# A change to a kernel

A Trainium2 kernel in raw Bass. Each change is traced through the code before it is run; then its result is given, and at the end why.

## The inputs

From the reference program:

~~~python
D_MODEL = 2048
BATCH = 1
SEQ = 256
DEPTH = 1
CHUNK = 64
EPS = 1e-6
POOL_WIDTH = 1024
POOL_WINDOWS = (2, 4, 8, 16)
N_POOL_GROUPS = 4
POOL_GROUP = POOL_WIDTH // N_POOL_GROUPS
N_Q_HEADS = 16
N_KV_HEADS = 4
HEAD_DIM = 64
ATTN_WIDTH = N_Q_HEADS * HEAD_DIM
KV_WIDTH = N_KV_HEADS * HEAD_DIM
WINDOW = 128
WINDOW_CHUNKS = WINDOW // CHUNK
CONV_WIDTH = 1024
CONV_KERNEL = 31
N_BRANCHES = 3
IN_SPLITS = (POOL_WIDTH, POOL_WIDTH, ATTN_WIDTH, KV_WIDTH, KV_WIDTH, ATTN_WIDTH,
             CONV_WIDTH, CONV_WIDTH, CONV_WIDTH, N_BRANCHES * D_MODEL)
IN_WIDTH = 2 * POOL_WIDTH + 2 * ATTN_WIDTH + 2 * KV_WIDTH + 3 * CONV_WIDTH + N_BRANCHES * D_MODEL
kernel_name = "hybrid_pool_swa_conformer_parallel"
_drawn_inputs = setup_inputs
def setup_inputs(seed: int = 0) -> dict:
    key = jax.random.key(seed)
    ks = jax.random.split(key, 20)
    f32 = jnp.float32
    def nrm(k, shape, scale):
        return jax.random.normal(k, shape, f32) * scale
    L, D = DEPTH, D_MODEL
    return {
        "x": nrm(ks[0], (BATCH, SEQ, D), 1.0),
        "c": nrm(ks[1], (BATCH, D), 1.0),
        "norm_g": 1.0 + nrm(ks[2], (L, D), 0.05),
        "w_ada": nrm(ks[3], (L, D, 3 * D), 0.5 * D ** -0.5),
        "b_ada": nrm(ks[4], (L, 3 * D), 0.01),
        "w_in": nrm(ks[5], (L, D, IN_WIDTH), D ** -0.5),
        "pool_w": nrm(ks[6], (L, N_POOL_GROUPS, POOL_GROUP, POOL_GROUP), POOL_GROUP ** -0.5),
        "pool_scale": 1.0 + nrm(ks[7], (L, POOL_WIDTH), 0.1),
        "attn_sink": nrm(ks[8], (L, N_Q_HEADS), 1.0),
        "conv_dw": nrm(ks[9], (L, CONV_KERNEL, CONV_WIDTH), CONV_KERNEL ** -0.5),
        "conv_dw_b": nrm(ks[10], (L, CONV_WIDTH), 0.01),
        "conv_ln_g": 1.0 + nrm(ks[11], (L, CONV_WIDTH), 0.05),
        "conv_ln_b": nrm(ks[12], (L, CONV_WIDTH), 0.01),
        "conv_pw": nrm(ks[13], (L, CONV_WIDTH, CONV_WIDTH), CONV_WIDTH ** -0.5),
        "w_branch_pool": nrm(ks[14], (L, POOL_WIDTH, D), POOL_WIDTH ** -0.5),
        "w_branch_attn": nrm(ks[15], (L, ATTN_WIDTH, D), ATTN_WIDTH ** -0.5),
        "w_branch_conv": nrm(ks[16], (L, CONV_WIDTH, D), CONV_WIDTH ** -0.5),
        "w_out": nrm(ks[17], (L, D, D), D ** -0.5),
        "final_g": 1.0 + nrm(ks[18], (D,), 0.05),
    }
def setup_inputs(seed=0):
    import zlib
    import numpy as np
    out = dict(_drawn_inputs(seed))
    spreads = {}
    factors = {'norm_g': 6.072,
     'b_ada': 8.0,
     'pool_scale': 5.814,
     'attn_sink': 8.0,
     'conv_dw_b': 64.0,
     'conv_ln_g': 49.522,
     'conv_ln_b': 200.0}
    for name, (base, spread) in spreads.items():
        noise = np.random.default_rng([zlib.crc32(name.encode()), seed]).standard_normal(out[name].shape)
        drawn = base * np.exp(spread * noise) if base else spread * noise
        out[name] = __import__('jax').numpy.asarray(drawn.astype(out[name].dtype))
    for name, factor in factors.items():
        out[name] = (out[name] * factor).astype(out[name].dtype)
    return out
~~~

## The kernel

This version passes the check below. Parts that the changes do not touch are left out, as marked.

~~~python
import concourse.bass as bass
from concourse import mybir
from contextlib import ExitStack
P = 128
D_MODEL, SEQ = 2048, 256
TH = SEQ // P
KT = D_MODEL // P
COLS = 512
PK = 4
RING = 4
EPS = 1e-6
BRANCH = 1024
BT = BRANCH // P
# ... lines 14 to 17 left out
WINDOWS = (2, 4, 8, 16)
PAD = 16
# ... lines 20 to 73 left out
def shifts(g):
    return sum(load[0] == "shift" for load in LOADS[:g + 1])
def raws(g):
    return g + 1 - shifts(g)
# ... lines 78 to 84 stand in the diff
    ALU = mybir.AluOpType
    ACT = mybir.ActivationFunctionType
    AX = mybir.AxisListType.X
    SHARE = 1280
    base = 16512
    KB = 1024
    def at(name, shape, dt, offset):
        return nc.alloc_sbuf_tensor_at(name, shape, dt, offset=base + offset)
    act_h = at("act_h", [P, KT, SEQ], F32R, 0)
# ... lines 94 to 96 left out
    raw = [at(f"raw{s}", [P, PK, COLS], F32, offset * KB) for s, offset in enumerate((96, 104, 112, 120, 128, 184))]
# ... lines 98 to 104 left out
    part = {name: at(f"part_{name}", [P, TH, COLS], F32, offset * KB)
            for name, offset in (("a1", 192), ("b1", 196), ("u0", 160), ("u1", 164), ("zp0", 140))}
    vec_rows = at("vec_rows", [P, P], F32, 192 * KB)
    tap_rows = at("tap_rows", [P, BRANCH], F32, 193 * KB)
    conv_slots = at("conv_slots", [P, BT + 2, SLOT], F32, 128 * KB)
    conv_low = at("conv_low", [P, BT + 2, SLOT], F32R, 128 * KB)
    conv_acc = conv_slots[:, 0:BT, 0:SEQ]
    ln_rstd = at("ln_rstd", [P, SEQ], F32, 140 * KB)
    ln_newton = at("ln_newton", [P, SEQ], F32, 141 * KB)
    squares = at("squares", [P, BT, SEQ], F32, 176 * KB)
    c_h = at("c_h", [P, BT, SEQ], F32R, 176 * KB)
    c_l = conv_low[:, 0:BT, 0:SEQ]
    glu_a = [at("glu_a0", [P, TH, COLS], F32, 184 * KB), part["a1"]]
    glu_b = at("glu_b", [P, TH, COLS], F32, 188 * KB)
# ... lines 119 to 127 stand in the diff
    probs_t = at("probs_t", [P, 2, COLS], F32, 156 * KB)
    zs_attn = at("zs_attn", [P, BT, SEQ], F32, 176 * KB)
    z_tok = at("z_tok", [P, TH, COLS], F32, 192 * KB)
# ... lines 131 to 137 stand in the diff
    y_l = at("y_l", [P, BT, SEQ], F32R, 152 * KB)
    merged = at("merged", [P, TH, D_MODEL], F32, 160 * KB)
    gate_sig = [at("gate_sig0", [P, TH, COLS], F32, 184 * KB), at("gate_sig1", [P, TH, COLS], F32, 188 * KB)]
    zs_conv = [at("zs_conv0", [P, TH, COLS], F32, 192 * KB), at("zs_conv1", [P, TH, COLS], F32, 196 * KB)]
# ... lines 142 to 148 left out
    taps = at("taps", [P, TAPS * BT], F32, 201 * KB + 384)
# ... lines 150 to 156 left out
    inv_count = at("inv_count", [P, 4, PAD], F32, 201 * KB + 4992)
# ... lines 158 to 176 left out
    with ctx:
# ... lines 178 to 182 left out
        pa = bank("side_a", [P, 2 * COLS])
        pb = bank("side_b", [P, 2 * COLS])
        pa_tok = pa[:, :].rearrange("p (h c) -> p h c", h=TH)
        pb_tok = pb[:, :].rearrange("p (h c) -> p h c", h=TH)
# ... lines 187 to 205 left out
        part_silu = sem("part_silu")
# ... lines 207 to 219 left out
        pool_mm, pool_z_used = sem("pool_mm"), sem("pool_z_used")
# ... lines 221 to 225 left out
        y_t, y_high, y_ready = sem("y_transposed"), sem("y_high"), sem("y_ready")
        merged_ready = sem("merged_ready")
        blocks_ready, blocks_stored = sem("blocks_ready"), sem("blocks_stored")
        turned = {name: sem(f"turned_{name}") for name in TURNS}
# ... lines 230 to 246 left out
        for j in range(2):
            SOURCE[f"u{j}"] = (w_in, COL_POOL_U + COLS * j)
            SOURCE[f"q{j}"] = (w_in, COL_Q + COLS * j)
            SOURCE[f"zp{j}"] = (w_in, COL_POOL_Z + COLS * j)
# ... lines 251 to 258 left out
        def freed(name):
            return acc_free[NUM[name] % 2], NUM[name] // 2 + 1
        def sums_of(name):
            return acc[NUM[name] % 2] if name in NUM else pa_tok
        PARTS = WIDTH - STAY
        part_banks = [pa[:, 0:COLS], pa[:, COLS:2 * COLS], pb[:, COLS:2 * COLS]]
        def part_turn(m, h):
            return 2 * (PARTS * (m // WIDTH) + m % WIDTH - STAY) + h
        def scale_columns(q):
            return pb[:, 1:1 + PK] if q else pb[:, COLS:COLS + PK]
# ... lines 269 to 272 left out
        def unit_pair(u):
            return u // 4
        def unit_heads(u):
# ... lines 276 to 281 stand in the diff
        def _(sp):
            sp.dma_start(c_in, a["c"][0].rearrange("(p k) -> p k", k=KT)).then_inc(c_loaded, 16)
            for g, (kind, q, i) in enumerate(LOADS):
# ... lines 285 to 319 left out
        def _(pool):
# ... lines 321 to 334 left out
            nc.gpsimd.iota(inv_count[:, 3, :], pattern=[[1, PAD]], base=1, channel_multiplier=0,
# ... lines 336 to 343 left out
            pool.dma_start(pool_w[:, :, :, :], a["pool_w"][0].rearrange("g (k p) n -> p g k n", p=P)
                           ).then_inc(pool_w_loaded, 16)
            nc.gpsimd.memset(conv_slots[:, 2:BT + 2, 0:TAPS - 1], 0.0)
            nc.gpsimd.memset(pool_in[:, :, 0:PAD], 0.0).then_inc(pads_ready, 1)
            def store_blocks(name):
                pool.wait_ge(blocks_ready, TURNS.index(name) + 1)
                for a_ in range(4):
                    pool.dma_start(scratch[name].rearrange("j b n a i -> j (b n) a i")[:, :, a_, :],
                                   blocks[name][QUAD * a_:QUAD * (a_ + 1), :, :, :, :].rearrange("j b t h i -> j (b t h) i")
                                   ).then_inc(blocks_stored, 16)
                pool.wait_ge(blocks_stored, 16 * 4 * (TURNS.index(name) + 1))
            def load_turned(name, dst):
                pool.dma_start(dst.rearrange("p t s -> p (t s)"), scratch[name].rearrange("j b n a i -> b j (n a i)")
                               ).then_inc(turned[name], 16)
            def load_rows(name, dst):
                for t in range(4):
                    pool.dma_start(dst[:, t, :], scratch[name].rearrange("j b (t h) a i -> t b j (h a i)", t=4)[t]
                                   ).then_inc(turned[name], 16)
            store_blocks("glu0")
            load_rows("glu0", conv_slots[:, 2:6, TAPS - 1:SLOT])
            store_blocks("u0")
            load_rows("u0", pool_in[:, 0:4, PAD:PAD + SEQ])
            store_blocks("u1")
# ... lines 367 to 374 stand in the diff
            load_turned("q0", q_chan[:, 0, :, :])
            store_blocks("q1")
            load_turned("q1", q_chan[:, 1, :, :])
            store_blocks("z1")
            load_turned("z1", zs_attn[:, 4:8, :])
# ... lines 380 to 386 stand in the diff
        def _(act):
            def split(m):
                if m < M_END:
# ... lines 390 to 399 left out
                    if m in HALVED:
                        nc.scalar.activation(wh[:, m % RING, low, :], raw[SLOT_OF[g]][:, low, :], ACT.Copy
                                             ).then_inc(half_high, 1)
                        act.wait_ge(loaded[SLOT_OF[g]], landed(g))
                        nc.scalar.activation(wh[:, m % RING, rest, :], raw[SLOT_OF[g]][:, rest, :], ACT.Copy
                                             ).then_inc(high_done, 1)
                        return
                    nc.scalar.activation(wh[:, m % RING], raw[SLOT_OF[g]][:, :, :], ACT.Copy).then_inc(high_done, 1)
            def evacuate(name, dst, func):
                act.wait_ge(used, END[name])
                nc.scalar.activation(dst, sums_of(name)[:, :, :], func).then_inc(acc_free[NUM[name] % 2], 1)
# ... lines 411 to 418 stand in the diff
                act.wait_ge(x_loaded[h], 16)
                if h:
                    act.wait_ge(x_squared, h)
# ... lines 422 to 425 left out
            for b in range(4):
                spread(x_chan[:, 4 * b:4 * b + 4, :], x_side(b), x_t, b + 1, x_copied)
            def copy_shift(q):
                spread(shift_rows[:, :], pb[:, 0:COLS], shift_done, 4 * (q + 1), shift_copied)
            def first_split_tile(t):
                act.wait_ge(first_loaded, 16)
                nc.scalar.activation(wh[:, 0, t, :], raw[SLOT_OF[load_of(0)]][:, t, :], ACT.Copy).then_inc(first_high, 1)
            def first_split_rest():
# ... lines 434 to 436 left out
                nc.scalar.activation(wh[:, 0, tiles, :], raw[SLOT_OF[g]][:, tiles, :], ACT.Copy).then_inc(high_done, 1)
            def modulate_tile(t):
                act.wait_ge(first_products, 1)
                act.wait_ge(mod_ready, 1)
                nc.scalar.activation(act_h[:, t, :], h_tmp[:, t, :], ACT.Identity, bias=mod_shift[:, t:t + 1]
                                     ).then_inc(h_high, 1)
            def modulate_second():
                act.wait_ge(mod_ready, 2)
                act.wait_ge(h_ready, PK)
                for t in range(PK):
                    last = nc.scalar.activation(act_h[:, PK + t, :], x_chan[:, PK + t, :], ACT.Identity,
                                                scale=mod_scale[:, t:t + 1], bias=mod_shift[:, t:t + 1])
                last.then_inc(h_high, PK)
            def modulate(q):
                act.wait_ge(mod_ready, q + 1)
                act.wait_ge(h_ready, PK * q)
                for t in range(PK):
                    last = nc.scalar.activation(h_tmp[:, t, :], x_chan[:, PK * q + t, :], ACT.Identity,
                                                scale=mod_scale[:, t:t + 1], bias=mod_shift[:, t:t + 1])
                last.then_inc(h_full, 1)
                act.wait_ge(h_full, q - 1)
                nc.scalar.activation(act_h[:, PK * q:PK * q + PK, :], h_tmp[:, :, :], ACT.Copy).then_inc(h_high, PK)
# ... lines 459 to 503 left out
            def copy_probs(u):
                width = COLS * (u % 2 + 1)
                act.wait_ge(probs_td, u + 1)
                nc.scalar.activation(probs_t[:, :, :].rearrange("p k c -> p (k c)")[:, 0:width],
                                     pb[:, 0:width], ACT.Copy).then_inc(probs_copied, 1)
            def take_heads(name, dst, func):
                act.wait_ge(used, END[name])
                for h in range(TH):
                    last = nc.scalar.activation(
                        dst[:, h, :].rearrange("p (g k d) -> p k g d", k=2, g=GROUP),
                        sums_of(name)[:, h, :].rearrange("p (k g d) -> p k g d", k=2, g=GROUP), func)
                last.then_inc(acc_free[NUM[name] % 2], 1)
            def attention_high(p):
                act.wait_ge(attn_ready, 4 * (p + 1))
                act.wait_ge(scores_done, UNITS)
                nc.scalar.activation(y_h[:, 4 * p:4 * p + 4, :], zs_attn[:, 4 * p:4 * p + 4, :], ACT.Copy
                                     ).then_inc(y_high, 1)
# ... lines 521 to 524 left out
            def square_result(j, h, ready):
# ... lines 526 to 528 left out
                res = out_tmp[:, h, :] if j == 3 else x_res[:, h, bass.ts(j, COLS)]
                nc.scalar.activation(square_dump, res, ACT.Square,
                                     accum_out=out_sums[:, 4 * h + j:4 * h + j + 1]).then_inc(res_squared, 1)
            for m in range(OPENING - WIDTH - RING + 1, M_END):
                if m == 22:
                    evacuate("b0", glu_b[:, :, :], ACT.Sigmoid)
                if m == 25:
                    act.wait_ge(part_done, 2)
                    nc.scalar.activation(part["b1"][:, :, :], part["b1"][:, :, :], ACT.Sigmoid).then_inc(part_silu, 1)
                if m == 28:
                    act.wait_ge(part_done, 5)
                    nc.scalar.activation(pool_silu[0][:, :, :], part["zp0"][:, :, :], ACT.Silu).then_inc(part_silu, 1)
                if m == 31:
# ... lines 542 to 551 stand in the diff
                    take_heads("za0", z_tok, ACT.Silu)
                if m == 63:
                    act.wait_ge(merged_ready, 4)
                    take_heads("q0", q_tok, ACT.Copy)
                if m == 67:
                    evacuate("kv", kv_tok[:, :, :], ACT.Copy)
                if m == 69:
                    spread(k_chan[:, :, :], pb[:, 0:COLS].rearrange("p (t s) -> p t s", t=2), k_t, 1, k_copied)
                if m == 71:
                    act.wait_ge(blocks_ready, TURNS.index("q0") + 1)
                    take_heads("q1", q_tok, ACT.Copy)
                if m == 75:
                    act.wait_ge(blocks_ready, TURNS.index("z0") + 1)
# ... lines 565 to 575 left out
                if m == 91:
                    act.wait_ge(pv_done, UNITS)
                    evacuate("zc1", zs_conv[1][:, :, :], ACT.Silu)
                if m in (35, 39, 47, 51):
# ... lines 580 to 585 stand in the diff
                    if j < 2:
                        act.wait_ge(turned[("q1", "z1")[j]], 16)
                    gate_sigmoid(f"ga{j}", j % 2, 3 + j)
                if m in (115, 119, 127, 131):
# ... lines 590 to 597 left out
                if m == 99:
                    act.wait_ge(ln_scaled, 1)
                    for t in range(BT):
                        last = nc.scalar.activation(conv_slots[:, t, 0:SEQ], conv_slots[:, t, 0:SEQ], ACT.Silu,
                                                    scale=vec[:, V_LN_G + t:V_LN_G + t + 1],
                                                    bias=vec[:, V_LN_B + t:V_LN_B + t + 1])
                    last.then_inc(ln_silu, 1)
                if m == 100:
                    act.wait_ge(ln_silu, 1)
# ... lines 607 to 613 stand in the diff
                    if q:
                        act.wait_ge(gate_rows_mm, q)
                    else:
                        nc.scalar.activation(ones_high[:, :], ones[:, :], ACT.Copy)
                    nc.scalar.activation(gate_high[:, :], gate_sums[:, :], ACT.Copy).then_inc(sums_high, 1)
                if m in (131, 133, 135, 137):
                    j = (m - 131) // 2
                    spread(act_h[:, 4 * j:4 * j + 4, :], by_tiles((pb, pb, pa, pb)[j]), y_t, 5 + j, y_high)
                if m in (140, 144, 148):
                    for h in range(TH):
                        square_result((m - 140) // 4, h, (m - 140) // 4 + 1)
                if m == 138:
                    nc.scalar.activation(out_rstd, x_var, ACT.Sqrt)
                split(m + RING)
            for h in range(TH):
# ... lines 629 to 633 left out
                nc.scalar.activation(some, some, ACT.Copy, scale=out_rstd[:, h:h + 1]).then_inc(out_high, 1)
# ... lines 635 to 637 left out
        def _(dve):
# ... lines 639 to 658 left out
            def gate_weights(m):
# ... lines 660 to 664 left out
                nc.vector.tensor_tensor(weights, weights, row, ALU.mult).then_inc(weights_gated, 1)
            def low_halves(number, dst_h, dst_l, src):
                dve.wait_ge(y_high, number)
                nc.vector.tensor_tensor(dst_l, src[:, :].rearrange("p (t s) -> p t s", t=4),
                                        dst_h.bitcast(F32), ALU.subtract).then_inc(y_ready, 1)
            def turn_blocks(name, src):
                for h in range(TH):
                    last = nc.vector.transpose(blocks[name][:, :, :, h, :].rearrange("p b t i -> p t b i"),
                                               src[:, h, :].rearrange("p (t b j) -> p t b j", t=4, b=4))
                last.then_inc(blocks_ready, 1)
# ... lines 675 to 680 left out
            def vectors():
                dve.wait_ge(vec_t, 1)
                nc.vector.tensor_copy(vec[:, :], pa[:, 0:V_ROWS])
                nc.vector.tensor_copy(taps[:, :], pa[:, P:P + TAPS * BT]).then_inc(vec_ready, 1)
# ... lines 685 to 687 left out
            def scale_piece(q, i):
# ... lines 689 to 694 left out
                for t in range(PK):
                    src, column = raw[SLOT_OF[g]][:, t, :], c_act[:, PK * i + t:PK * i + t + 1]
                    if i == 0 and t == 0:
                        last = nc.vector.tensor_scalar(ada_sums[:, :], src, column, None, ALU.mult)
                    else:
                        last = nc.vector.scalar_tensor_tensor(ada_sums[:, :], src, column, ada_sums[:, :],
# ... lines 701 to 703 left out
                last.then_inc(raw_done, 1)
# ... lines 705 to 728 left out
            def first_scaled():
                dve.wait_ge(x_copied, 1)
                for t in range(PK):
                    last = nc.vector.tensor_scalar(h_tmp[:, t, :], x_chan[:, t, :], mod_scale[:, t:t + 1], None, ALU.mult)
                last.then_inc(first_products, 1)
            def hidden_tile(t):
# ... lines 735 to 737 left out
                nc.vector.scalar_tensor_tensor(act_l[:, t, :], h_tmp[:, t, :], mod_shift[:, t:t + 1],
                                               act_h[:, t, :].bitcast(F32), ALU.add, ALU.subtract).then_inc(h_ready, 1)
            def hidden_full():
                dve.wait_ge(mod_ready, 2)
                dve.wait_ge(h_ready, PK)
                for t in range(PK):
                    last = nc.vector.tensor_scalar(h_tmp[:, t, :], x_chan[:, PK + t, :], mod_scale[:, t:t + 1],
                                                   mod_shift[:, t:t + 1], ALU.mult, ALU.add)
                chained(last)
            def hidden_low(q):
                dve.wait_ge(h_high, PK * (q + 1))
                nc.vector.tensor_tensor(act_l[:, PK * q:PK * q + PK, :], h_tmp[:, :, :],
                                        act_h[:, PK * q:PK * q + PK, :].bitcast(F32), ALU.subtract).then_inc(h_ready, PK)
# ... lines 751 to 757 left out
            def last_part(name):
# ... lines 759 to 762 left out
                if name in NUM:
                    ins.then_inc(acc_free[NUM[name] % 2], 1)
                    dve.wait_ge(*freed(name))
# ... lines 766 to 772 left out
            nc.vector.tensor_scalar(x_var, x_sum, 1.0 / D_MODEL, EPS, ALU.mult, ALU.add).then_inc(var_ready, 1)
            dve.wait_ge(var_ready, 1)
            inverse_root(x_rstd, x_var, newton, 1)
            for h in range(TH):
                last = nc.vector.tensor_scalar(x_tok[:, h, :], x_tok[:, h, :], x_rstd[:, h:h + 1], None, ALU.mult)
            last.then_inc(x_scaled, 1)
# ... lines 779 to 831 left out
            def conv_tap(i):
                pair, rest = i // (2 * TAPS), i % (2 * TAPS)
                k, t = rest // 2, 2 * pair + rest % 2
                if i == 0:
                    dve.wait_ge(pads_ready, 1)
                    dve.wait_ge(turned["glu0"], 64)
                if pair == 2 and rest == 0:
                    dve.wait_ge(turned["glu1"], 64)
                window, tap = conv_slots[:, t + 2, k:k + SEQ], taps[:, TAPS * t + k:TAPS * t + k + 1]
                sums = conv_slots[:, t, 0:SEQ]
                if k == 0:
                    if pair:
                        dve.wait_ge(conv_dve, i - 1)
                    ins = nc.vector.tensor_scalar(sums, window, tap, vec[:, V_DW_B + t:V_DW_B + t + 1],
                                                  ALU.mult, ALU.add)
                else:
                    dve.wait_ge(conv_dve, i - 1)
                    ins = nc.vector.scalar_tensor_tensor(sums, window, tap, sums, ALU.mult, ALU.add)
                ins.then_inc(conv_dve, 1)
            def pool_windows(i):
                dve.wait_ge(pads_ready, 1)
                dve.wait_ge(turned[f"u{i}"], 64)
                for g in (2 * i, 2 * i + 1):
                    u = pool_in[:, 2 * g:2 * g + 2, :]
                    src, reach = u, 1
                    for step in range(g + 1):
                        dst = (win_a, win_b)[step % 2]
                        lo = 2 * reach - 1
                        chained(nc.vector.tensor_tensor(dst[:, :, lo:PAD + SEQ], src[:, :, lo:PAD + SEQ],
                                                        src[:, :, lo - reach:PAD + SEQ - reach], ALU.add))
                        src, reach = dst, 2 * reach
                    early = src[:, :, PAD:2 * PAD]
                    chained(nc.vector.tensor_tensor(early, early,
                                                    inv_count[:, g:g + 1, :].broadcast_to([P, 2, PAD]), ALU.mult))
                    tokens = u[:, :, PAD:2 * PAD]
                    nc.vector.tensor_tensor(tokens, early, tokens, ALU.subtract)
                    tokens = u[:, :, 2 * PAD:PAD + SEQ]
                    last = nc.vector.scalar_tensor_tensor(tokens, src[:, :, 2 * PAD:PAD + SEQ], 1.0 / WINDOWS[g],
                                                          tokens, ALU.mult, ALU.subtract)
                    if g == 2 * i:
# ... lines 872 to 885 stand in the diff
                masked = probs[:, 0:GROUP * width].rearrange("p (g k) -> p g k", g=GROUP)
                shown = mask[:, 0:P] if u % 2 == 0 else mask[:, P:P + SEQ]
                first = 2 * GROUP * unit_pair(u)
# ... lines 889 to 897 left out
                nc.vector.scalar_tensor_tensor(masked, scores, HEAD_DIM ** -0.5,
                                               shown.unsqueeze(1).broadcast_to([P, GROUP, width]),
                                               ALU.mult, ALU.add).then_inc(scores_read, 1)
# ... lines 901 to 904 left out
                nc.vector.tensor_scalar(neg_max, row_max, -1.0, None, ALU.mult).then_inc(max_ready, 1)
            def normalize(u):
# ... lines 907 to 911 left out
                nc.vector.tensor_tensor(heads, heads, inv_den.unsqueeze(2).broadcast_to([P, GROUP, width]), ALU.mult
                                        ).then_inc(probs_ready, 1)
            def attend(u):
                h, tile = u % 2, 4 * unit_pair(u) + PAIRS * (u // 2 % 2)
                dve.wait_ge(pv_done, u + 1)
                dve.wait_ge(turned[f"z{unit_pair(u)}"], 16)
# ... lines 918 to 920 left out
            def attention_low(p):
                tiles = slice(4 * p, 4 * p + 4)
                dve.wait_ge(y_high, 3 + p)
                dve.wait_ge(probs_td, UNITS)
                nc.vector.tensor_tensor(y_l[:, tiles, :], zs_attn[:, tiles, :], y_h[:, tiles, :].bitcast(F32), ALU.subtract
                                        ).then_inc(y_ready, 1)
            def merge(branch, j):
# ... lines 928 to 930 left out
                dve.wait_ge(*freed("g" + branch + str(j)))
                dve.wait_ge(used, END[name])
                if branch == "p":
                    nc.vector.tensor_tensor(total, sums_of(name)[:, :, :], gates, ALU.mult
                                            ).then_inc(acc_free[NUM[name] % 2], 1)
                    dve.wait_ge(*freed(name))
                    nc.vector.engine_nop().then_inc(merged_ready, 1)
                else:
                    nc.vector.tensor_tensor(gates, sums_of(name)[:, :, :], gates, ALU.mult
                                            ).then_inc(acc_free[NUM[name] % 2], 1)
                    dve.wait_ge(*freed(name))
                    nc.vector.tensor_tensor(total, total, gates, ALU.add).then_inc(merged_ready, 1)
            def gate_piece(q, i):
# ... lines 944 to 947 left out
                for t in range(PK):
                    column, src = c_act[:, PK * i + t:PK * i + t + 1], raw[SLOT_OF[g]][:, t, :]
                    if i == 0 and t == 0:
                        last = nc.vector.tensor_scalar(gate_sums[:, :], src, column, None, ALU.mult)
                    else:
# ... lines 953 to 956 left out
                        last = nc.vector.scalar_tensor_tensor(gate_sums[:, :], src, column, gate_sums[:, :],
                                                              ALU.mult, ALU.add)
                    last.then_inc(gate_summed if t < PK - 1 else raw_done, 1)
            def residual(j):
                name, cols = f"o{j}", bass.ts(j, COLS)
# ... lines 962 to 964 left out
                nc.vector.tensor_tensor(out_tmp[:, :, :], sums_of(name)[:, :, :],
                                        gate_rows[:, cols].unsqueeze(1).broadcast_to([P, TH, COLS]), ALU.mult
                                        ).then_inc(acc_free[NUM[name] % 2], 1)
                dve.wait_ge(*freed(name))
                nc.vector.tensor_tensor(x_res[:, :, cols], x_res[:, :, cols], out_tmp[:, :, :], ALU.add
                                        ).then_inc(res_ready, 1)
            def scale_result(j):
                cols = bass.ts(j, COLS)
# ... lines 973 to 975 left out
                nc.vector.tensor_tensor(x_res[:, :, cols], x_res[:, :, cols],
                                        final_rows[:, cols].unsqueeze(1).broadcast_to([P, TH, COLS]), ALU.mult)
            taps_done = 0
            for m in range(OPENING - WIDTH - RING + 1, M_END):
                if m == 20:
                    add_part(m)
                if m == 22:
                    dve.wait_ge(*freed("b0"))
                    nc.vector.tensor_tensor(glu_a[0][:, :, :], sums_of("a0")[:, :, :], glu_b[:, :, :], ALU.mult
                                            ).then_inc(acc_free[NUM["a0"] % 2], 1)
                    dve.wait_ge(*freed("a0"))
                    turn_blocks("glu0", glu_a[0][:, :, :])
                if m in (23, 24, 25, 26, 27):
                    last_part(OPEN[m - 21])
                if m in (25, 26):
                    dve.wait_ge(part_done, m - 22)
                    turn_blocks(f"u{m - 25}", part[f"u{m - 25}"][:, :, :])
                if m == 26:
                    dve.wait_ge(part_silu, 1)
                    nc.vector.tensor_tensor(glu_a[1][:, :, :], glu_a[1][:, :, :], part["b1"][:, :, :], ALU.mult
# ... lines 996 to 1001 stand in the diff
                    pool_gated((m - 34) // 2)
                if m in (37, 39):
                    b = (m - 37) // 2
# ... lines 1005 to 1011 stand in the diff
                if m == 61:
                    dve.wait_ge(*freed("za0"))
                    dve.wait_ge(merged_ready, 4)
                    turn_blocks("z0", z_tok[:, :, :])
                if m == 65:
                    dve.wait_ge(*freed("q0"))
                    dve.wait_ge(turned["z0"], 16)
                    turn_blocks("q0", q_tok[:, :, :])
                if m == 73:
                    dve.wait_ge(*freed("q1"))
                    dve.wait_ge(turned["q0"], 16)
                    turn_blocks("q1", q_tok[:, :, :])
                if m == 77:
                    dve.wait_ge(*freed("za1"))
                    turn_blocks("z1", z_tok[:, :, :])
# ... lines 1027 to 1035 left out
                if m == 92:
                    dve.wait_ge(conv_dve, BT * TAPS)
                    nc.vector.tensor_reduce(ln_stat[:, :], conv_acc.rearrange("p t s -> p s t"), AX, ALU.add
                                            ).then_inc(ln_partial, 1)
                if m == 94:
                    dve.wait_ge(ln_summed, 1)
                    chained(nc.vector.tensor_scalar(ln_stat[:, :], pa[:, 0:SEQ], 1.0 / BRANCH, None, ALU.mult))
# ... lines 1043 to 1048 left out
                if m == 98:
                    dve.wait_ge(ln_sq_summed, 1)
                    nc.vector.tensor_scalar(ln_stat[:, :], pa[:, COLS:COLS + SEQ], 1.0 / BRANCH, EPS,
                                            ALU.mult, ALU.add).then_inc(var_ready, 1)
                    dve.wait_ge(var_ready, 2)
                    inverse_root(ln_rstd[:, :], ln_stat[:, :], ln_newton[:, :], 2)
                    nc.vector.tensor_tensor(conv_acc, conv_acc, ln_rstd[:, :].unsqueeze(1).broadcast_to([P, BT, SEQ]),
                                            ALU.mult).then_inc(ln_scaled, 1)
# ... lines 1057 to 1060 left out
                if m in (110, 112):
                    j = (m - 110) // 2
                    name = f"pw{j}"
                    dve.wait_ge(*freed(f"zc{j}"))
# ... lines 1065 to 1075 left out
                if m in (116, 122, 128, 134):
# ... lines 1077 to 1080 left out
                    nc.vector.tensor_tensor(row, row, pa[:, 0:COLS], ALU.add).then_inc(gate_added, 1)
# ... lines 1082 to 1106 left out
            for h in range(TH):
# ... lines 1108 to 1115 left out
                nc.vector.tensor_scalar(total, total, 1.0 / D_MODEL, EPS, ALU.mult, ALU.add).then_inc(var_ready, 1)
# ... lines 1117 to 1119 left out
                for lo in (0, SHARE // 2):
                    some = x_res[:, h, lo:lo + SHARE // 2]
                    nc.vector.tensor_scalar(some, some, out_rstd[:, h:h + 1], None, ALU.mult).then_inc(out_ready, 1)
        @block.tensor
        def _(pe):
# ... lines 1125 to 1163 left out
            def transpose4(dst, src, ready):
                for t in range(4):
                    for h in range(TH):
                        ins = nc.tensor.transpose(dst[:, SEQ * t + P * h:SEQ * t + P * (h + 1)],
                                                  src(h, t), ident[:, :])
                ins.then_inc(ready, 1)
            def block_of(buf, col=0):
                return lambda h, t: buf[:, h, col + P * t:col + P * (t + 1)]
# ... lines 1172 to 1208 left out
            def x_transposes(b):
                if b >= 2:
                    pe.wait_ge(x_copied, b - 1)
                dst = x_side(b)
# ... lines 1213 to 1233 left out
            def busy(columns):
                nc.tensor.matmul(pa[:, COLS:COLS + columns], ident[:, :], x_tok[:, 0, 0:columns], start=True, stop=True)
# ... lines 1236 to 1246 left out
            for k in range(QUARTERS - 1):
                if k:
                    pe.wait_ge(h_ready, PK * (k + 1))
                for j in range(WIDTH):
# ... lines 1251 to 1253 left out
                    elif j < STAY:
                        piece(act_h, act_l, PK * k, m, sums_of(OPEN[j]), k == 0, False)
# ... lines 1256 to 1260 left out
                        modulation(k + 1)
            pe.wait_ge(h_ready, KT)
            def pool_mix(i):
                pe.wait_ge(mixed_ready, i + 1)
# ... lines 1265 to 1277 stand in the diff
                h = u % 2
                width = P * (h + 1)
                if u:
                    pe.wait_ge(scores_read, u)
                else:
                    pe.wait_ge(y_ready, 2)
                pe.wait_ge(turned[f"q{unit_pair(u)}"], 16)
                pe.wait_ge(k_copied, 1)
                for n, j, hkv, g in sorted(unit_heads(u), key=lambda head: (head[3], head[1])):
                    rows = slice(HEAD_DIM * j, HEAD_DIM * (j + 1))
                    ins = nc.tensor.matmul(pa[:, SEQ * n:SEQ * n + width], q_chan[rows, unit_pair(u), g, P * h:P * (h + 1)],
                                           k_chan[rows, unit_pair(u), 0:width], start=True, stop=True)
                ins.then_inc(scores_done, 1)
            def unit_transpose(u):
# ... lines 1292 to 1296 left out
                for kt in range(h + 1):
                    for g in range(GROUP):
                        ins = nc.tensor.transpose(pb[:, COLS * kt + P * g:COLS * kt + P * (g + 1)],
                                                  probs[:, g * width + P * kt:g * width + P * (kt + 1)], ident[:, :])
                ins.then_inc(probs_td, 1)
            def unit_values(u):
                h = u % 2
                pe.wait_ge(probs_copied, u + 1)
                for kt in range(h + 1):
                    for j in range(2):
                        first = SEQ + HEAD_DIM * (2 * unit_pair(u) + j)
                        ins = nc.tensor.matmul(pb[HEAD_DIM * j:HEAD_DIM * (j + 1), 0:PAIRS * P],
# ... lines 1309 to 1312 left out
            def column_sums(dst, ready):
                nc.tensor.matmul(dst, ones[:, :], ln_stat[:, :], start=True, stop=True).then_inc(ready, 1)
            for m in range(OPENING - WIDTH, M_END - RING):
# ... lines 1316 to 1323 left out
                lhs = (act_h, act_l)
                if name in ("bp0", "ba0", "bc0"):
                    lhs = (y_h, y_l)
                    pe.wait_ge(y_ready, {"bp0": 1, "ba0": 3, "bc0": 5}[name] + i)
                elif name[0] == "b" and name[1] in "pac":
                    lhs = (y_h, y_l)
                elif name[:2] == "pw":
                    lhs = (c_h, c_l)
                    pe.wait_ge(ln_ready, 1)
                elif name == "o0":
                    pe.wait_ge(y_ready, 7 + i)
# ... lines 1335 to 1346 stand in the diff
                    for t in range(2):
                        for h in range(TH):
                            ins = nc.tensor.transpose(pb[:, SEQ * t + P * h:SEQ * t + P * (h + 1)],
# ... lines 1350 to 1359 left out
                if m == 93:
                    pe.wait_ge(ln_partial, 1)
                    pe.wait_ge(scores_read, UNITS)
                    column_sums(pa[:, 0:SEQ], ln_summed)
                if m == 97:
                    pe.wait_ge(ln_partial, 2)
                    column_sums(pa[:, COLS:COLS + SEQ], ln_sq_summed)
                if m in (111, 113):
                    b = (m - 111) // 2
                    pe.wait_ge(*freed(f"pw{b}"))
                    if b:
                        pe.wait_ge(y_ready, 4)
                    else:
                        pe.wait_ge(var_ready, 2)
                    transpose4((pa, pb)[b], block_of(zs_conv[b]), y_t)
                if m in (114, 120, 126, 132):
# ... lines 1376 to 1379 left out
                    else:
                        pe.wait_ge(y_ready, 5)
# ... lines 1382 to 1384 left out
                if m in (131, 133, 135, 137):
# ... lines 1386 to 1389 left out
                    else:
                        pe.wait_ge(y_ready, (6, 7, 0, 8)[j])
                    transpose4((pb, pb, pa, pb)[j], block_of(merged, COLS * j), y_t)
            pe.wait_ge(*freed("o1"))
# ... lines 1394 to 1420 left out
~~~

## The check

Each version is built for the chip and then run in the instruction-level simulator with its race detector on. The run must end, and the outputs must be finite and agree with the reference within bounds. A version can fail by a data race, a semaphore race, a deadlock, NaN or inf, wrong values, a read of memory that it has not written, or a refusal by the build. The simulator fills memory that was never written with NaN and refuses most reads of bytes that still belong to an earlier tile.

## Change 1, to the kernel above

~~~diff
--- before.py
+++ after.py
@@ -78,7 +78,7 @@
 HALVED = (1, WIDTH - 2, WIDTH - 1, WIDTH)
 TAPS_AT = {m: 4 for m in range(27, 89)}
 QUAD = 32
-TURNS = ("glu0", "u0", "u1", "glu1", "z0", "q0", "q1", "z1")
+TURNS = ("glu0", "u0", "u1", "glu1", "zp0", "zp1", "z0", "q0", "q1", "z1")
 def program(nc, a, out):
     F32 = mybir.dt.float32
     F32R = mybir.dt.float32r
@@ -119,9 +119,9 @@
     pool_in = at("pool_in", [P, BT, PAD + SEQ], F32, 144 * KB)
     win_a = at("win_a", [P, 2, PAD + SEQ], F32, 144 * KB + 8704)
     win_b = at("win_b", [P, 2, PAD + SEQ], F32, 144 * KB + 10880)
-    pool_silu = [part["zp0"], at("pool_silu1", [P, TH, COLS], F32, 188 * KB)]
+    pool_silu = [part["zp0"], at("pool_silu1", [P, TH, COLS], F32, 164 * KB)]
     pool_w = at("pool_w", [P, 4, 2, SEQ], F32, 168 * KB)
-    zs_pool = at("zs_pool", [P, TH, BRANCH], F32, 176 * KB)
+    zs_pool = at("zs_pool", [P, BT, SEQ], F32, 176 * KB)
     k_chan = at("k_chan", [P, KV_HEADS // 2, SEQ], F32, 140 * KB)
     q_chan = at("q_chan", [P, 2, GROUP, SEQ], F32, 144 * KB)
     probs = at("probs", [P, GROUP * SEQ], F32, 152 * KB)
@@ -131,7 +131,8 @@
     q_tok = at("q_tok", [P, TH, COLS], F32, 188 * KB)
     kv_tok = at("kv_tok", [P, TH, COLS], F32, 196 * KB)
     blocks = {name: at(f"blocks_{name}", [P, 4, 4, TH, QUAD], F32, offset * KB)
-              for name, offset in (("glu0", 176), ("u0", 180), ("u1", 184), ("glu1", 196), ("z0", 184), ("q0", 184), ("q1", 184), ("z1", 188))}
+              for name, offset in (("glu0", 176), ("u0", 180), ("u1", 184), ("glu1", 196),
+                                   ("zp0", 188), ("zp1", 160), ("z0", 184), ("q0", 184), ("q1", 184), ("z1", 188))}
     scratch = {name: nc.dram_tensor(f"turned_{name}", (QUAD, 4, 4 * TH, 4, QUAD), F32, kind="Internal").ap()
                for name in TURNS}
     y_h = at("y_h", [P, BT, SEQ], F32R, 144 * KB)
@@ -276,6 +277,8 @@
             for n in range(GROUP):
                 j = n // PAIRS
                 yield n, j, 2 * unit_pair(u) + j, PAIRS * (u // 2 % 2) + n % PAIRS
+        def by_tiles(bank_):
+            return bank_[:, :].rearrange("p (t s) -> p t s", t=4)
         def score_step(u):
             return 71 + 2 * u
         @block.sync
@@ -367,8 +370,11 @@
             load_rows("u1", pool_in[:, 4:8, PAD:PAD + SEQ])
             store_blocks("glu1")
             load_rows("glu1", conv_slots[:, 6:10, TAPS - 1:SLOT])
+            for i in range(2):
+                store_blocks(f"zp{i}")
+                load_turned(f"zp{i}", zs_pool[:, 4 * i:4 * i + 4, :])
             store_blocks("z0")
-            pool.wait_ge(y_t, 2)
+            pool.wait_ge(y_ready, 2)
             load_turned("z0", zs_attn[:, 0:4, :])
             store_blocks("q0")
             pool.wait_ge(used, END["bp3"])
@@ -380,7 +386,7 @@
             pool.wait_ge(used, END["pw1"])
             pool.dma_start(x_res[:, :, :], x_rows).then_inc(x_res_loaded, 16)
             pool.dma_start(final_rows[:, :], a["final_g"].partition_broadcast(P)).then_inc(final_loaded, 16)
-            pool.wait_ge(y_t, 4)
+            pool.wait_ge(y_t, 2)
             pool.dma_start(gate_rows[:, :], a["b_ada"][0, 2 * D_MODEL:3 * D_MODEL].partition_broadcast(P)
                            ).then_inc(gate_b_loaded, 16)
         @block.scalar
@@ -411,8 +417,6 @@
             def spread(dst, src, ready, count, signal):
                 act.wait_ge(ready, count)
                 nc.scalar.activation(dst, src, ACT.Copy).then_inc(signal, 1)
-            def by_tiles(bank_):
-                return bank_[:, :].rearrange("p (t s) -> p t s", t=4)
             act.wait_ge(c_loaded, 16)
             nc.scalar.activation(c_act, c_in, ACT.Silu).then_inc(c_ready, 1)
             for h in range(TH):
@@ -542,10 +546,10 @@
                     evacuate("zp1", pool_silu[1][:, :, :], ACT.Silu)
                 if m in (36, 38):
                     b = (m - 36) // 2
-                    act.wait_ge(y_t, 1 + b)
+                    act.wait_ge(pool_z_used, 1 + b)
                     for t in range(4):
                         k = 4 * b + t
-                        last = nc.scalar.activation(y_h[:, k, :], (pb, pa)[b][:, bass.ts(t, SEQ)], ACT.Copy,
+                        last = nc.scalar.activation(y_h[:, k, :], zs_pool[:, k, :], ACT.Copy,
                                                     scale=vec[:, V_POOL_SCALE + k:V_POOL_SCALE + k + 1])
                     last.then_inc(y_high, 1)
                 if m == 59:
@@ -580,6 +584,8 @@
                     j = (35, 39, 47, 51).index(m)
                     if j == 0:
                         act.wait_ge(turned["u1"], 64)
+                    if j == 1:
+                        act.wait_ge(turned["zp0"], 16)
                     gate_sigmoid(f"gp{j}", j % 2, max(j - 1, 0))
                 if m in (79, 83, 99, 103):
                     j = (79, 83, 99, 103).index(m)
@@ -607,7 +613,7 @@
                     nc.scalar.activation(c_h[:, :, :], conv_acc, ACT.Copy).then_inc(ln_high, 1)
                 if m in (111, 113):
                     b = (m - 111) // 2
-                    spread(y_h[:, 4 * b:4 * b + 4, :], by_tiles((pa, pb)[b]), y_t, 3 + b, y_high)
+                    spread(y_h[:, 4 * b:4 * b + 4, :], by_tiles((pa, pb)[b]), y_t, 1 + b, y_high)
                 if m in (113, 119, 125, 131):
                     q = (m - 113) // 6
                     act.wait_ge(raw_done, raws(LOAD_OF["gate", q, 3]))
@@ -872,14 +878,10 @@
                         chained(last)
                 last.then_inc(mixed_ready, 1)
             def pool_gated(i):
-                half = zs_pool[:, :, bass.ts(i, COLS)]
+                half = zs_pool[:, 4 * i:4 * i + 4, :]
                 dve.wait_ge(pool_mm, i + 1)
-                if i:
-                    dve.wait_ge(*freed("zp1"))
-                else:
-                    dve.wait_ge(part_silu, 2)
-                nc.vector.tensor_tensor(half, (pb_tok, pa_tok)[i], pool_silu[i][:, :, :], ALU.mult
-                                        ).then_inc(pool_z_used, 1)
+                dve.wait_ge(turned[f"zp{i}"], 16)
+                nc.vector.tensor_tensor(half, by_tiles((pb, pa)[i]), half, ALU.mult).then_inc(pool_z_used, 1)
             def score_max(u):
                 width = P * (u % 2 + 1)
                 scores = pa[:, :].rearrange("p (g k) -> p g k", g=GROUP)[:, :, 0:width]
@@ -996,6 +998,12 @@
                                             ).then_inc(glu_ready, 1)
                     dve.wait_ge(glu_ready, 1)
                     turn_blocks("glu1", glu_a[1][:, :, :])
+                if m == 29:
+                    dve.wait_ge(part_silu, 2)
+                    turn_blocks("zp0", pool_silu[0][:, :, :])
+                if m == 32:
+                    dve.wait_ge(*freed("zp1"))
+                    turn_blocks("zp1", pool_silu[1][:, :, :])
                 if m in (31, 33):
                     pool_windows((m - 31) // 2)
                 if m in (34, 36):
@@ -1005,7 +1013,7 @@
                     dve.wait_ge(y_high, 1 + b)
                     for t in range(4):
                         k = 4 * b + t
-                        last = nc.vector.scalar_tensor_tensor(y_l[:, k, :], (pb, pa)[b][:, bass.ts(t, SEQ)],
+                        last = nc.vector.scalar_tensor_tensor(y_l[:, k, :], zs_pool[:, k, :],
                                                               vec[:, V_POOL_SCALE + k:V_POOL_SCALE + k + 1],
                                                               y_h[:, k, :].bitcast(F32), ALU.mult, ALU.subtract)
                     last.then_inc(y_ready, 1)
@@ -1265,13 +1273,12 @@
                 pe.wait_ge(pool_w_loaded, 16)
                 pe.wait_ge(turned[f"u{i}"], 64)
                 dst = (pb, pa)[i]
-                for h in range(TH):
-                    for gg in range(2):
-                        g = 2 * i + gg
+                for gg in range(2):
+                    g = 2 * i + gg
+                    for t in range(2):
                         for k in range(2):
-                            lo = PAD + P * h
-                            ins = nc.tensor.matmul(dst[:, COLS * h + SEQ * gg:COLS * h + SEQ * (gg + 1)],
-                                                   pool_in[:, 2 * g + k, lo:lo + P], pool_w[:, g, k, :],
+                            ins = nc.tensor.matmul(dst[:, bass.ts(2 * gg + t, SEQ)], pool_w[:, g, k, bass.ts(t, P)],
+                                                   pool_in[:, 2 * g + k, PAD:PAD + SEQ],
                                                    start=(k == 0), stop=(k == 1))
                 ins.then_inc(pool_mm, 1)
             def unit_scores(u):
@@ -1335,12 +1342,6 @@
                 piece(*lhs, PK * i, m, sums_of(name), first, i == pieces - 1)
                 if m in (33, 35):
                     pool_mix((m - 33) // 2)
-                if m == 36:
-                    pe.wait_ge(pool_z_used, 1)
-                    transpose4(pb, block_of(zs_pool, 0), y_t)
-                if m == 38:
-                    pe.wait_ge(pool_z_used, 2)
-                    transpose4(pa, block_of(zs_pool, COLS), y_t)
                 if m == 69:
                     pe.wait_ge(*freed("kv"))
                     pe.wait_ge(y_ready, 1)
~~~

### Trace

1. The diff, hunk by hunk.
 - `TURNS` gains "zp0", "zp1" after "glu1".
 - `pool_silu[1]` moves from 188 to 164 KB. `zs_pool` becomes `[P, BT, SEQ]` at 176 KB.
 - `blocks` gains zp0 at 188 KB and zp1 at 160 KB.
 - `by_tiles` moves to the outer scope.
 - The Pool queue stores and loads zp0 and zp1. The z0 load waits `y_ready` 2 instead of `y_t` 2, and the `gate_rows` load waits `y_t` 2 instead of 4.
 - ScalarE: y_h at m=36/38 reads `zs_pool` after `pool_z_used`. Gate j=1 waits `turned["zp0"]`. The spreads at m=111/113 wait `y_t` 1+b instead of 3+b.
 - VectorE: `pool_gated` multiplies in channel layout, `turn_blocks` for zp0/zp1 appear at m=29/32, and y_l reads `zs_pool`.
 - TensorE: `pool_mix` swaps its operands, and the two `transpose4(..., y_t)` at m=36/38 are gone.

2. Turn order. `blocks_ready` is raised by glu0 (m=22), u0 (25), u1 (26), glu1 (26), zp0 (29), zp1 (32), z0 (61), q0, q1, z1. The new tuple has that order, so `TURNS.index(name) + 1` gives 5 and 6 for the new pair. `blocks_stored` reaches 64·5 = 320, then 384, each total awaited before the next load. The counts agree.

3. Layout. `turn_blocks` puts channel 128t+32b+j in partition 32a+j, indexed (b, t, h, i). `load_turned` reads `b j (n a i)`, giving partition 32b+j, tile t, token 128h+32a+i. `pool_mix` now has stationary `pool_w[:, g, k, ts(t, P)]` (128×128) and moving `pool_in[:, 2g+k, PAD:PAD+SEQ]` (128×256), into columns `ts(2*gg+t, SEQ)`. For i=0 the tiles are 0..3; for i=1, g=2, t=0 gives tile 4i+0 = 4. Both operands of the product are channel-major with equal tile numbers. Each k=0/k=1 pair finishes before the next `start` in the same bank, so the cleared bits hurt no open sum.

4. Does `pool_silu1` at 164–168 KB collide with `part["u1"]`, read by VectorE at m=26? ScalarE at m=28 waits `part_done` 5, raised by `last_part(OPEN[6])` at VectorE m=27, after that turn. ScalarE writes at m=31. Closed by `act.wait_ge(part_done, 5)`.

5. Blocks zp1 at 160–164 KB overlay `part["u0"]`. VectorE reads u0 at m=25 and writes zp1 at m=32, after `pool_windows(0)` at m=31 waited `turned["u0"]`. Merged writes in 160–176 KB follow bp0, whose second piece needs `y_ready` 2, behind `turned["zp1"]`. Ordered.

6. Blocks zp0 at 188–192 KB overlay `glu_b`, last read at VectorE m=22 and covered by `freed("a0")`. The next writer is `gate_sig[1]` at ScalarE m=39, behind `turned["zp0"]` 16, which the Pool queue reaches only after the store's full count. The load into 176–180 KB overlays blocks glu0, whose store had completed; 180–184 KB overlays blocks u0, likewise stored.

7. Does y_h tile 0..3 (144–148 KB) hit `pool_in` while `pool_mix(1)` runs? `pool_in` tile 4 starts at 144 KB + 4352 B, above 4096 B. Tiles 0..3 were read before `pool_mm` 1, which `pool_z_used` 1 implies, and `pool_windows(1)` at m=33 precedes `pool_gated(0)`. No overlap with the running product.

8. y_l tile 0 starts at 152 KB, and `pool_in` tile 7 ends at 144 KB + 8704 B = 152.5 KB, so 512 B overlap with an operand of `pool_mix(1)`. The removed TensorE transpose used to order this. VectorE at m=36 runs `pool_gated(1)`, which waits `pool_mm` 2, before y_l at m=37. Closed by `dve.wait_ge(pool_mm, i + 1)` with i=1.

9. Operand rules and reuse. `pool_gated` has one PSUM input (`by_tiles`) and one SBUF input; the Trainium skill's PSUM page allows at most one PSUM tensor input for VectorE. The same-engine read of `zs_pool` at m=37/39 is behind `y_high` 1+b, which follows `pool_z_used` 1+b. The z0 load over `zs_pool` waits `y_ready` 2, after both readers.

10. Now the count of `y_t`. Before, increments came from TensorE m=36, 38 (1, 2), m=111, 113 (3, 4), and m=131, 133, 135, 137 (5..8). The first two are removed, so m=111/113 give 1, 2 and the last four give 3, 4, 5, 6. The waits: `gate_rows` 2 fits, and the spreads at m=111/113 with 1+b fit.

11. The remaining waiter is ScalarE at m in (131, 133, 135, 137): `spread(act_h[:, 4*j:4*j+4, :], by_tiles((pb, pb, pa, pb)[j]), y_t, 5 + j, y_high)`. No hunk touches it. j=0 waits for 5, j=1 for 6, j=2 for 7, j=3 for 8. The old counts match 5..8 exactly, which confirms that the left-out lines hold no further increment.

12. Walk it. TensorE m=131 transposes into `pb`, and `y_t` = 3. ScalarE waits for 5. TensorE m=133 waits `y_ready` 7. `y_ready` holds 2 from pool, 2 from attention and 2 from conv, so 6. The seventh comes from a low half of this group, which waits for a `y_high` that the blocked ScalarE spread must raise. So `y_t` stays at 3. Even with every transpose issued the total is 6, below the 7 that j=2 asks. The cycle is ScalarE on TensorE, TensorE on VectorE, VectorE on ScalarE.

13. Weighing. The layout and the reused bytes close on named waits, and no race was found ahead of this point. The unrenumbered `5 + j` asks for more increments than exist, on every schedule. The forecast is a hang near step 131, before the output projection can finish.

Verdict before the run: it deadlocks (chance of passing: 3 in 100).

### Result

The version deadlocked.

~~~text
DeadlockException: Deadlock detected!
simulate(): machine quiescent with 27 timeline(s) still parked — deadlock:
  core 0 I-1333: parked on SemWait { wait: SyncWait { sync_type: semaphore, id: 182, ant_name: Some("y_transposed"), wait_mode: sem_ge_imm, wait_value: Some(5), wait_reg: None }, receive_overhead_ns: 8 }
  core 0 I-3018: parked on SemWait { wait: SyncWait { sync_type: semaphore, id: 183, ant_name: Some("y_high"), wait_mode: sem_ge_imm, wait_value: Some(7), wait_reg: None }, receive_overhead_ns: 7 }
  core 0 I-513: parked on SemWait { wait: SyncWait { sync_type: semaphore, id: 118, ant_name: Some("raw_done"), wait_mode: sem_ge_imm, wait_value: Some(168), wait_reg: None }, receive_overhead_ns: 0 }
  core 0 I-7004: parked on SemWait { wait: SyncWait { sync_type: semaphore, id: 184, ant_name: Some("y_ready"), wait_mode: sem_ge_imm, wait_value: Some(7), wait_reg: None }, receive_overhead_ns: 29 }
[cut]
~~~

## Trying a fix

Steps 10 to 12 found this fault. The message parks `y_transposed` at 5, `y_high` at 7 and `y_ready` at 7, the chain of step 12. The spread's `5 + j` must become `3 + j`; the other printed `y_t` waits are already renumbered.

~~~diff
--- before.py
+++ after.py
@@ -625,5 +625,5 @@
                 if m in (131, 133, 135, 137):
                     j = (m - 131) // 2
-                    spread(act_h[:, 4 * j:4 * j + 4, :], by_tiles((pb, pb, pa, pb)[j]), y_t, 5 + j, y_high)
+                    spread(act_h[:, 4 * j:4 * j + 4, :], by_tiles((pb, pb, pa, pb)[j]), y_t, 3 + j, y_high)
                 if m in (140, 144, 148):
                     for h in range(TH):
~~~

The four waits become 3, 4, 5 and 6, one for each transpose of `merged`, so each spread again follows its own transposes and `y_high` can reach 7. All increments of `y_t` come from TensorE in order, so no count is met early. The deadlock may have hidden a layout or value error of the new pool path, but the tile numbers and the reused bytes agree on the printed lines. A pass is likely. Chance of passing: 92 in 100.

The patched version passed the check.

The pass confirms that `3 + j` removes the deadlock and that the simulator then finds no race, NaN or wrong value; the patched version was not run on a chip. The patch cures the fault, adds no wait and keeps the whole change. The forecast's claim that all increments come from TensorE rests partly on left-out lines. No run tested one hunk of the change alone.

## Why change 1 failed

The rule comes from the code: `transpose4(..., y_t)` raises the semaphore once per call, and each waiter names an absolute total. A call removed early therefore lowers every later total. Before the change, the calls at m=36 and m=38 supplied counts 1 and 2, and these made `5 + j` right. A chip would hang too, since the code's semaphore cycle has no exit, and the Trainium skill's "Debugging Trainium Hangs" names unsatisfiable waits as a cause.

The trace in hindsight. Steps 10 to 12 decided it, and they hold. Step 4 rests on the left-out body of `last_part` for where `part_done` reaches 5, and step 11 infers from the old counts that the left-out lines hold no further increment. The failing run does not settle the layout in step 3, since the outputs were never compared; the patched version passed the check with those layout lines untouched. The trace named no second fault, and the patched version showed none.

To carry over. When a change removes increments of a semaphore whose waits use absolute totals, list every remaining increment in order and match each wait against it, including waits in code that no hunk touches.
